# A change to a kernel

A Trainium2 kernel in Tile. Each change is traced through the code before it is run; then its result is given, and at the end why.

## The inputs

From the reference program:

~~~python
D_MODEL = 1024
BATCH = 1
SEQ = 256
DEPTH = 2
GRID_W = 64
CTX_LEN = 256
EPS = 1e-6
MIX_W = D_MODEL
S5_W = D_MODEL // 4
S5_GROUP = 16
S5_GROUPS = S5_W // S5_GROUP
S5_STATE = 64
MLA_V = 64
MLA_W = D_MODEL // 2
MLA_HEADS = MLA_W // MLA_V
MLA_NOPE = 64
MLA_ROPE = 32
MLA_Q_RANK = 384
MLA_KV_RANK = 256
MLA_SCALE = 1.0 / math.sqrt(MLA_NOPE + MLA_ROPE)
ROPE_BASE = 10000.0
Q_BLOCK = 128
HY_W = D_MODEL // 4
HY_ORDER = 2
HY_POS_EMB = 33
HY_FILTER_W = 64
HY_MIN_DECAY = math.log(1e-2) / 1.5
HY_MAX_DECAY = math.log(1e-2) / 0.3
P_IN = S5_W + MLA_Q_RANK + MLA_KV_RANK + MLA_ROPE + 3 * HY_W
MOE_GROUPS = 4
MOE_PER_GROUP = 8
MOE_EXPERTS = MOE_GROUPS * MOE_PER_GROUP
MOE_TOP_K = 2
MOE_HIDDEN = 512
MOE_BLOCK = 256
kernel_name = 'hybrid_s5_mla_hyena_hmoe_diffusion'
~~~

The reference program's inputs, by name, type and shape:

~~~text
x: float32 [1, 256, 1024]
c: float32 [1, 1024]
ctx: float32 [1, 256, 1024]
c_ctx: float32 [1024]
ada_w: float32 [2, 1024, 6144]
ada_b: float32 [2, 6144]
norm1_g: float32 [2, 1024]
norm2_g: float32 [2, 1024]
w_in: float32 [2, 1024, 1696]
s5_lambda_re: float32 [2, 2, 16, 64]
s5_lambda_im: float32 [2, 2, 16, 64]
s5_log_dt: float32 [2, 2, 16]
s5_b_re: float32 [2, 2, 16, 64, 16]
s5_b_im: float32 [2, 2, 16, 64, 16]
s5_c_re: float32 [2, 2, 16, 16, 64]
s5_c_im: float32 [2, 2, 16, 16, 64]
s5_d: float32 [2, 256]
s5_glu_w: float32 [2, 256, 256]
mla_q_norm_g: float32 [2, 384]
mla_kv_norm_g: float32 [2, 256]
mla_w_uq: float32 [2, 384, 768]
mla_w_ukv: float32 [2, 256, 1024]
hy_short_w: float32 [2, 3, 768]
hy_short_b: float32 [2, 768]
hy_f_w1: float32 [2, 33, 64]
hy_f_b1: float32 [2, 64]
hy_f_w2: float32 [2, 64, 64]
hy_f_b2: float32 [2, 64]
hy_f_w3: float32 [2, 64, 1024]
hy_f_b3: float32 [2, 1024]
hy_f_freq: float32 [2, 2, 64]
hy_bias: float32 [2, 2, 256]
mix_norm_g: float32 [2, 1024]
w_out: float32 [2, 1024, 1024]
moe_w_group: float32 [2, 1024, 4]
moe_w_expert: float32 [2, 1024, 32]
moe_w1: float32 [2, 32, 1024, 512]
moe_w3: float32 [2, 32, 1024, 512]
moe_w2: float32 [2, 32, 512, 1024]
final_g: float32 [1024]
~~~

## The kernel

This version passes the check below. Parts that the changes do not touch are left out, as marked.

~~~python
import math
from contextlib import ExitStack
import numpy as np
import concourse.bass as bass
import concourse.tile as tile
from concourse import mybir
F32 = mybir.dt.float32
F32R = mybir.dt.float32r
BF = mybir.dt.bfloat16
I32 = mybir.dt.int32
AF = mybir.ActivationFunctionType
OP = mybir.AluOpType
AX = mybir.AxisListType
D = 1024
NT = 512
NS = 256
KD = 8
EPS = 1e-6
HEADS = 8
SCALE = 1.0 / math.sqrt(96.0)
NE = 32
CAP = 64
MAGIC = 12582912.0
INV2PI = 1.0 / (2.0 * math.pi)
C1 = 6.28125
C2 = 2.0 * math.pi - 6.28125
PI_CLIP = 3.1415925
BIG = 1.0e30
NPAGE = 44
NEARLY = 5
NFIRST, NSTEP, NLAST, NAHEAD = 26, 1, 10, 6
PLAN = [
    {'lag': 2, 'ts': True, 'vs': False, 'nbank': (3, 3, 2), 'kvs': True,
     'qs': True, 'ps': True, 'order': 'ahsd', 'na': 1, 'ro': 2,
     'la': 2, 'early': (0, 0), 'late': False, 'eo': 3, 'ao': 5,
     'tok': (4, 1, 8, 8), 'mid': 1, 'first': 'rdca', 'pump': 24, 'sq': 3},
    {'lag': 2, 'ts': True, 'vs': True, 'nbank': (3, 3, 2), 'kvs': True,
     'qs': True, 'ps': False, 'order': 'ahsd', 'na': 1, 'ro': 2,
     'la': 3, 'early': (16, 2), 'late': False, 'eo': 3, 'ao': 3,
     'tok': (4, 1, 8, 8), 'mid': 2, 'first': 'acrd', 'pump': 16, 'sq': 3},
]
FIN = {1: 2, 3: 2, 5: 2, 7: 2}
CP_ADAB, CP_N1, CP_N2, CP_QG, CP_KVG, CP_MIX, CP_SW, CP_SB, CP_D = 0, 48, 56, 64, 67, 69, 77, 95, 101
CP_W = 105
def seg(s):
    return slice(s * NS, (s + 1) * NS)
def weave(*gens):
    gens = [g if isinstance(g, tuple) else (g, 1) for g in gens]
    while gens:
        left = []
        for g, n in gens:
            for _ in range(n):
                if next(g, gens) is gens:
                    break
            else:
                left.append((g, n))
        gens = left
def build(tc, A, dbg=None):
# ... lines 59 to 61 left out
    cpool = ctx.enter_context(tc.tile_pool(name="cpool", bufs=1))
    pool = ctx.enter_context(tc.tile_pool(name="pages", bufs=NPAGE))
    PS = [None]
# ... lines 65 to 67 left out
    def uid(n):
        cnt[0] += 1
        return f"{stage[0]}{n}_{cnt[0]}"
    def cons(shape, dt=F32, tag=None):
        t = uid(tag or "c")
        return cpool.tile(shape, dt, name=t, tag=t)
    def bank(p=128, n=512, side=False):
        k = min(int(side), 2)
        return PS[0].tile([p, n], F32, name=uid("b"), tag=("ps", "pa", "pd")[k], bufs=plan[0]["nbank"][k])
    def page(dt=F32):
        return pool.tile([128, 1024], dt, name=uid("pg"), tag="pg")
    def halves(w=512):
        rest = []
        def half(dt=F32):
            if not rest:
                p = page()
                rest.extend(p[:, c:c + w] for c in range(1024 - w, -1, -w))
            t = rest.pop()
            return t if dt is F32 else t.bitcast(dt)
        return half
    def load(src, p=128, dt=F32):
        t = page(dt)
        n = 1
        for k in src.shape[1:]:
            n *= k
        d = t[:p, :n]
        nc.sync.dma_start(d if dt is F32 else d.bitcast(F32), src.rearrange("p a b -> p (a b)") if len(src.shape) == 3 else src)
        return t
    def act(out, in_, f, **kw):
        nc.scalar.activation(out, in_, f, **kw)
    def copy(j, out, in_):
        (nc.vector.tensor_copy if j % 2 else nc.scalar.copy)(out, in_)
    cT = cons([128, KD, 2], tag="cT")
    nc.sync.dma_start(cT, A["cT"])
# ... lines 102 to 120 left out
    xT = cons([128, KD, NT], tag="xT")
    def ada_part(i, part, early=False):
        def named(f):
            st_, stage[0] = stage[0], "ADA"
            r = f()
            stage[0] = st_
            return r
        half = halves()
        ws = []
        if early:
            ws = [named(lambda: load(A["adaw"][i, part, k])) for k in range(KD)]
            yield
        b = named(lambda: [bank(side=2), bank(side=2)])
        for k in range(KD):
            w = ws.pop(0) if early else named(lambda: load(A["adaw"][i, part, k]))
            q = k % 4
            for h in range(2):
                nc.tensor.matmul(b[h][32 * q:32 * q + 32, :], cact[:, k, :], w[:, h * 512:(h + 1) * 512],
                                 start=(k < 4), stop=(k >= 4), tile_position=(0, 32 * q))
            if k % 4 == 3:
                yield
        m = mods[i][:, part * 8:part * 8 + 8, :]
        for h in range(2):
            s = named(half)
            copy(h if not early else 0, s, b[h])
            o = named(lambda: bank(side=2))
            for c in range(4):
# ... lines 148 to 151 left out
        if part in (1, 4):
# ... lines 153 to 156 left out
    def add_square(acc, t, half):
        sq = half()[:, 0:t.shape[-1]]
        act(sq, t, AF.Square)
        if len(acc) > 1:
            nc.vector.tensor_add(acc[0], acc[0], acc.pop())
        acc.append(sq)
    def rstd_columns(acc, nch, n, b, early=0):
        nt = n // 128
        for j, sq in enumerate(acc):
            for t in range(nt):
                nc.tensor.matmul(b[:, 2 * t:2 * t + 2], sq[:, t * 128:(t + 1) * 128], ones2,
                                 start=(j == 0 and t == 0), stop=(j == len(acc) - 1 and t == nt - 1))
        r = cpool.tile([128, 4], F32, name=uid("rs"), tag="rs", bufs=4)
        act(r[:, 0:nt], b[:, 0:2 * nt:2], AF.Sqrt, scale=1.0 / nch, bias=epsT)
        nc.vector.reciprocal(r[:, 0:nt], r[:, 0:nt])
        return r
    def rstd_of(tiles, nch, n=NT, side=False, acc=None):
        if acc is None:
            half, acc = halves(), []
            for t in tiles:
                add_square(acc, t, half)
        r = rstd_columns(acc, nch, n, bank(side=side))
        b = bank(n=n, side=side)
        for t in range(n // 128):
            nc.tensor.transpose(b[:, t * 128:(t + 1) * 128], r[:, t:t + 1].to_broadcast([128, 128]), ident)
        return b
    def scaled(dst, k, rstd, As, s0):
        o = s0 * NS
        for s in range(s0, 2):
            c = slice(s * NS - o, (s + 1) * NS - o)
            nc.vector.scalar_tensor_tensor(dst[:, c], xT[:, k, seg(s)], As[:, k, s:s + 1], rstd[:, c],
                                           op0=OP.mult, op1=OP.mult)
    nsplit = [0]
    def split(lo, hi, full, eng=None):
        act(hi, full, AF.Copy)
        if eng is None:
            nsplit[0] += 1
            eng = nc.gpsimd if nsplit[0] % 2 else nc.vector
        eng.tensor_sub(lo, full, hi.bitcast(F32))
    def sin_reduced(k, x):
        nc.vector.tensor_scalar(k, x, INV2PI, MAGIC, op0=OP.mult, op1=OP.add)
        nc.vector.tensor_scalar(k, k, MAGIC, None, op0=OP.subtract)
        nc.vector.scalar_tensor_tensor(x, k, -C1, x, op0=OP.mult, op1=OP.add)
        nc.vector.scalar_tensor_tensor(x, k, -C2, x, op0=OP.mult, op1=OP.add)
        nc.vector.tensor_scalar(x, x, PI_CLIP, -PI_CLIP, op0=OP.min, op1=OP.max)
    class Stream:
        def __init__(self, i):
            self.src = [A["w13"][i, e, k] if k < KD else A["w2"][i, e, k - KD] for e in range(NE) for k in range(KD + 4)]
            self.pages, self.used, self.limit = [], 0, 0
        def pump(self, limit=None):
            self.limit = self.limit if limit is None else limit
            while len(self.pages) < min(len(self.src), self.used + self.limit):
                self.pages.append(load(self.src[len(self.pages)]))
        def next(self):
            if self.used:
                self.pages[self.used - 1] = None
            self.pump()
            self.used += 1
            return self.pages[self.used - 1]
    class MixerWeights:
        def __init__(self, i):
            self.todo = [A["win"][i, m] for m in range(13)] + [A["ukv"][i, k] for k in range(2)]
            self.todo += [A["uq"][i, k] for k in range(3)] + [A["wout"][i, m] for m in range(KD)]
            self.ready = []
        def ahead(self, n, eng=None):
            while self.todo and len(self.ready) < n:
                w = load(self.todo.pop(0))
                wh, wl = page(F32R), page(F32R)
                split(wl, wh, w, eng)
                self.ready.append((wh, wl))
        def next(self, n=2):
            self.ahead(1)
            w = self.ready.pop(0)
            self.ahead(n)
            return w
    mixer_weights = [MixerWeights(i) for i in range(2)]
    def layer_weights(i):
        V = {}
        chp = chps[i]
        cut = []
        def small(shape):
            n = 1
            for d_ in shape[1:]:
                n *= d_
            if not cut or cut[1] + n > 1024:
                cut[:] = [page(), 0]
            t = cut[0][:shape[0], cut[1]:cut[1] + n]
            cut[1] += n
            if len(shape) == 2:
                return t
            names = "abc"[:len(shape) - 1]
            return t.rearrange("p (%s) -> p %s" % (" ".join(names), " ".join(names)), **dict(zip(names, shape[1:])))
        X = {}
        def start_s5():
            stage[0] = "S5a"
            lam = small([128, 3, 16])
            nc.sync.dma_start(lam, A["s5lam"][i])
            sp = load(A["s5bc"][i])
            br, bi, cr, ci = (sp[:, j * 256:(j + 1) * 256].rearrange("p (g h) -> p g h", h=16) for j in range(4))
            eye = small([128, 16])
            nc.sync.dma_start(eye, A["eye16"])
            X.update(lam=lam, br=br, bi=bi, cr=cr, ci=ci, eye=eye)
            yield
# ... lines 260 to 273 left out
        def unit(e):
            nc.vector.tensor_mul(X["usq"][:, 0:2], e, e)
            nc.vector.tensor_add(X["usq"][:, 2], X["usq"][:, 0], X["usq"][:, 1])
            nc.vector.tensor_scalar(X["usq"][:, 2], X["usq"][:, 2], -0.5, 1.5, op0=OP.mult, op1=OP.add)
            nc.vector.tensor_mul(e, e, X["usq"][:, 2:3].to_broadcast([128, 2, 16]))
        def powers():
# ... lines 280 to 298 left out
            P = small([128, 2, 9, 16])
# ... lines 300 to 324 left out
            B = Bt[:, 0:512].rearrange("p (r g h) -> p r g h", r=2, g=16)
# ... lines 326 to 346 left out
            PR = small([128, 2, 8, 16])
            nc.vector.tensor_copy(PR[0:64], P[0:64, :, 1:9])
            nc.vector.tensor_copy(PR[64:128], P[64:128, :, 8:0:-1])
            PV = small([128, 2, 8, 16])
# ... lines 351 to 359 left out
                def v4(t):
                    return t.rearrange("p (g e h) -> p g e h", g=4, h=16)
# ... lines 362 to 374 left out
        def s5_drive_matrices():
            stage[0] = "S5a"
            half, hv = halves(), halves()
            M = [[half() for _ in range(4)] for _ in range(2)]
# ... lines 379 to 391 left out
        def s5_rotation():
            stage[0] = "S5r"
            E = small([128, 6, 2, 16])
            mag = X["mag"]
            def square(d, a):
                nc.vector.tensor_mul(X["usq"][:, 0:2], a, a)
                nc.vector.scalar_tensor_tensor(d[:, 1], a[:, 0], 2.0, a[:, 1], op0=OP.mult, op1=OP.mult)
                nc.vector.tensor_sub(d[:, 0], X["usq"][:, 0], X["usq"][:, 1])
# ... lines 400 to 412 left out
            T = [page(), page()]
# ... lines 414 to 498 left out
        def s5_readout_matrices():
            stage[0] = "S5a"
            half, hv = halves(), halves()
            R = V["R"] = [[half() for _ in range(4)] for _ in range(2)]
# ... lines 503 to 508 left out
            KT = page()
            BM = [[half(), half()], [half(), half()]]
# ... lines 511 to 549 left out
            W = V["W"] = [page(), page()]
# ... lines 551 to 559 left out
    V_ = [layer_weights(i) for i in range(2)]
    class Router:
        def __init__(self, i):
            self.i, self.s0 = i, i
            self.n = NT - i * NS
            self.nt = self.n // 128
            self.seg = [(i * NS + 128 * t) // NS for t in range(self.nt)]
# ... lines 567 to 598 left out
        def channel(self, k):
            stage[0] = "ROUT"
            i, s0, n = self.i, self.s0, self.n
            c0 = s0 * NS
            x = xT[:, k, c0:]
            add_square(self.acc, x, self.sq)
            xa = self.xs()
            for s in range(s0, 2):
                c = slice(s * NS - c0, (s + 1) * NS - c0)
                act(xa[:, c], x[:, c], AF.Copy, scale=A2s[i][:, k, s:s + 1])
            self.xa.append(xa)
        def products(self, k):
            stage[0] = "ROUT"
            for t in range(self.nt):
                nc.tensor.matmul(self.lg[:, t * 36:(t + 1) * 36], xT[:, k, self.s0 * NS + t * 128:self.s0 * NS + (t + 1) * 128], self.rw[self.seg[t]][:, k],
                                 start=(k == 0 and t == 0), stop=(k == KD - 1 and t == self.nt - 1))
        def logits(self):
            stage[0] = "ROUT"
            self.r = rstd_columns(self.acc, D, self.n, bank())
            return self.lg
# ... lines 619 to 640 left out
        def rests(self):
            stage[0] = "ROUT"
            for n, (t, c, o) in enumerate(self.full):
                (nc.vector if n % PLAN[self.i]["tok"][2] < PLAN[self.i]["tok"][3] else nc.gpsimd).tensor_sub(
                    self.hL[t][:, c], o, self.hH[t][:, c].bitcast(F32))
    def mixer(i, acc):
# ... lines 647 to 653 left out
        PS[0] = mctx.enter_context(tc.tile_pool(name=f"ps{i}", bufs=1, space=bass.MemoryType.PSUM))
        xctx = ExitStack()
        mx = xctx.enter_context(tc.tile_pool(name=f"mx{i}", bufs=1))
        V = V_[i]
# ... lines 658 to 663 left out
        hH, hL = [], []
        def inputs(k, rstd1):
            stage[0] = "INP"
            p = page()
            t = V["ht"]()
            scaled(t, k, rstd1, A1, 0)
            hh, hl = p[:, 0:512].bitcast(F32R), p[:, 512:1024].bitcast(F32R)
            for s in range(2):
                act(hh[:, seg(s)], t[:, seg(s)], AF.Identity, bias=mod[:, k, s:s + 1])
                nc.vector.scalar_tensor_tensor(hl[:, seg(s)], t[:, seg(s)], mod[:, k, s:s + 1],
                                               hh[:, seg(s)].bitcast(F32), op0=OP.add, op1=OP.subtract)
            hH.append(hh)
            hL.append(hl)
        ahead, weights = mixer_weights[i].ahead, mixer_weights[i].next
        def mm3(b, k, wk, c0, first, last):
            (wh, w), c = wk, slice(k * 128, (k + 1) * 128)
            for n, (a_, b_) in enumerate(((wh, hH), (wh, hL), (w, hH))):
                nc.tensor.matmul(b, a_[:, c], b_[k][:, c0:], start=(first and n == 0), stop=(last and n == 2))
        def project(m, c0=0):
            w = weights(pl["la"])
            b = bank(n=NT - c0, side=pl["ps"] and m % 2)
            for k in range(KD):
                mm3(b, k, w, c0, k == 0, k == KD - 1)
            return b
        def s5_chunks(u):
# ... lines 689 to 703 left out
            U = [half(), half()]
# ... lines 705 to 711 left out
        def Ug(g):
            o = (g % 4) * 128 + (g // 8) * 64
            return V["U"][(g % 8) // 4][:, o:o + 64]
        def s5_scan():
            T, rho = V["rot"], V["rho"]
            Sc = V["Sc"] = [page(), page()]
            for g8 in range(2):
# ... lines 719 to 721 left out
                D_ = [Dr[:, 0:512], Dr[:, 512:1024]]
# ... lines 723 to 738 left out
                G = [Gp[:, 0:512], Gp[:, 512:1024]]
                X = [x[:, 0:512], x[:, 512:1024]]
# ... lines 741 to 761 left out
        def Wg(g):
            j = (g % 4) * 4 + g // 4
            return V["W"][j // 8][:, (j % 8) * 128:(j % 8 + 1) * 128]
# ... lines 765 to 858 left out
        def normed(tiles, g0, r):
            out = []
            half = halves(tiles[0].shape[1])
            for m, t in enumerate(tiles):
                hi, lo = half(F32R), half(F32R)
                g = chp[:, g0 + m:g0 + m + 1]
                nc.vector.scalar_tensor_tensor(t, t, g, r, op0=OP.mult, op1=OP.mult)
                split(lo, hi, t, nc.vector)
                out.append((hi, lo))
            return out
        def three(w, x):
            (wh, wl), (xh, xl) = w, x
            return ((wh, xh), (wh, xl), (wl, xh))
        def kv_norm():
            stage[0] = "QKV"
            V["kvn"] = normed(V["kv"], CP_KVG, rstd_of(V["kv"], 256))
            yield
        def q_norm():
            stage[0] = "QKV"
            V["cqn"] = normed(V["cq"], CP_QG, rstd_of(V["cq"], 384, nq))
            yield
# ... lines 880 to 910 left out
        def queries():
# ... lines 912 to 916 left out
            yield
            def up(c0, n=nq, c=slice(0, nq)):
                b = bank(n=n, side=pl["qs"] and c0 // 128 % 2)
                for k in range(3):
                    for j, (a_, x_) in enumerate(three(uq[k], cqn[k])):
                        nc.tensor.matmul(b, a_[:, c0:c0 + 128], x_[:, c], start=(k == 0 and j == 0), stop=(k == 2 and j == 2))
                return b
# ... lines 924 to 946 left out
        def attention():
# ... lines 948 to 950 left out
            def scores(h):
                stage[0] = "ATT"
                half = halves()
                st = mx.tile([128, 4, 4], F32, name=uid("st"), tag="st", bufs=5)
# ... lines 955 to 1025 left out
        def hyena():
# ... lines 1027 to 1029 left out
            FX = load(A["FX"])
            Fx, IF = FX[:, 0:512], FX[:, 512:1024]
            hx = halves(nq)
            def blk(t, n):
                return t[:, n * 128:(n + 1) * 128]
            def sv(t, w=256):
                return t.rearrange("p (s c) -> p s c", c=w)
# ... lines 1037 to 1057 left out
            for o_ in range(2):
                Y = [[], []]
                for r in range(2):
                    stage[0] = "HY"
                    half = halves(nq)
                    X = []
# ... lines 1064 to 1067 left out
                    def kb(t):
                        return t[:, None, o_ * 256:o_ * 256 + 256].to_broadcast([128, nsg, 256])
# ... lines 1070 to 1129 left out
        def chain(*gens):
            for g in gens:
                yield from g
# ... lines 1133 to 1135 left out
            def squares():
                half = halves()
                for k in range(KD):
                    add_square(acc, xT[:, k, :], half)
                    yield
# ... lines 1141 to 1174 left out
        Y = []
        def merged(tl, n, o_, acc=None):
            stage[0] = "OUT"
            r = rstd_of(tl, n, nq, acc=acc)
            for j, (hi, lo) in enumerate(normed(tl, CP_MIX + o_, r)):
                Y.append((o_ + j, hi, lo))
            yield
        router = Router(i)
        def ada_rest():
            for p in parts:
                yield from ada_part(*p)
                if p == (i, 4):
                    router.start()
                    yield
        def s5_end():
            yield from s5_readout()
            yield from merged(V["ytl"], 256, 0)
        def hyena_end():
            yield from hyena()
            yield from merged(V["hz"][4:6], 256, 6)
        last = dict(a=lambda: chain(tail, attention()), h=hyena_end, s=s5_end, d=ada_rest)
        weave(*((last[c](), pl["na"] if c == "a" else 1) for c in pl["order"]))
        ahead(pl["ao"])
        weave(merged(ymla, 512, 2, msq))
        stage[0] = "OUT"
        def out_matmuls(w, b, ns):
            for n in ns:
                k, yh, yl = Y[n]
                c = slice(k * 128, (k + 1) * 128)
                for j, (a_, y_) in enumerate(three(w, (yh, yl))):
                    nc.tensor.matmul(b, a_[:, c], y_, start=(n == 0 and j == 0), stop=(n == KD - 1 and j == 2))
        last_part = iter(()) if pl["late"] else ada_part(i, 5, True)
        next(last_part, None)
# ... lines 1208 to 1233 left out
    def moe(i, pctx, router, ws, last_part):
# ... lines 1235 to 1238 left out
        nt = n // 128
        mctx = ExitStack()
        mo = mctx.enter_context(tc.tile_pool(name=f"mo{i}", bufs=1))
        stage[0] = "ROUT"
        half = halves()
        def keep(shape, dt=F32):
            t = uid("k")
            return mo.tile(shape, dt, name=t, tag=t)
        arena = page()
        used = [0]
        def sc(*shape):
            k = nt
            for d_ in shape:
                k *= d_
            t = arena[:, used[0]:used[0] + k]
            used[0] += k
            if len(shape) == 1:
                return t.rearrange("p (t a) -> p t a", t=nt)
            return t.rearrange("p (t a b) -> p t a b", t=nt, a=shape[0])
        ws.pump(max(PLAN[i]["pump"], ws.limit))
        lg = router.logits()
        L = sc(36)
# ... lines 1261 to 1266 left out
        def first_max(v, w, onehot, m):
            nc.vector.tensor_reduce(m, v, axis=AX.X, op=OP.max)
            nc.vector.tensor_tensor(onehot, v, m.to_broadcast([128, nt, w]), op=OP.is_equal)
            nc.vector.tensor_mul(onehot, onehot, desc[:, None, 0:w].to_broadcast([128, nt, w]))
            d = sc(1)
            nc.vector.tensor_reduce(d, onehot, axis=AX.X, op=OP.max)
            nc.vector.tensor_tensor(onehot, onehot, d.to_broadcast([128, nt, w]), op=OP.is_equal)
        next(last_part, None)
        stage[0] = "ROUT"
# ... lines 1276 to 1291 left out
        maskb = mo.tile([128, nt, NE], BF, name=uid("mb"), tag="mb")
        gob = go[:, :, :, None].to_broadcast([128, nt, 4, 8])
        nc.vector.tensor_mul(maskb.rearrange("p t (g e) -> p t g e", g=4), gob, mk8[:, :, None, :].to_broadcast([128, nt, 4, 8]))
        b = bank()
        for t in range(nt):
            for j in range(t + 1):
                nc.tensor.matmul(b[:, t * NE:(t + 1) * NE], triu if j == t else onesb, maskb[:, j, :],
                                 start=(j == 0), stop=(j == t))
        pos = keep([128, nt, NE])
        nc.vector.scalar_tensor_tensor(pos, b[:, 0:nt * NE].rearrange("p (t e) -> p t e", e=NE), 1.0, maskb,
                                       op0=OP.add, op1=OP.mult)
        hH, hL = router.hH, router.hL
        G_, X_, info_, Y_, GT_ = {}, {}, {}, {}, {}
        def choose(q):
            G_[q] = page(F32R)[:, 0:nt * 4 * CAP].rearrange("p (t e c) -> p t e c", t=nt, e=4)
            nc.vector.tensor_tensor(G_[q], iotaN[:, None, None, 1:CAP + 1].to_broadcast([128, nt, 4, CAP]),
                                    pos[:, :, 4 * q:4 * q + 4, None].to_broadcast([128, nt, 4, CAP]), op=OP.is_equal)
            xp = [page().rearrange("p (e k c) -> p e k c", e=2, k=KD) for _ in range(2)]
            X_[q] = [xp[e // 2][:, e % 2] for e in range(4)]
        stage[0] = "MOE"
        choose(0)
        router.rests()
        ge, gs = sc(4), sc(1)
        nc.gpsimd.tensor_sub(ge, gl, gm.to_broadcast([128, nt, 4]))
        act(ge, ge, AF.Exp)
        nc.vector.tensor_reduce(gs, ge, axis=AX.X, op=OP.add)
        gw = sc(1)
        nc.vector.reciprocal(gw, gs)
        g1, g2 = sc(1), sc(1)
        nc.gpsimd.tensor_sub(g2, v2, v1)
        act(g2, g2, AF.Exp)
# ... lines 1323 to 1334 left out
        for t in range(nt):
            nc.tensor.matmul(b[:, 0:NE], onesb, maskb[:, t, :], start=(t == 0), stop=(t == nt - 1))
        nm = NT // CAP - 1
        over = half()[:, 0:NE * (1 + nm)].rearrange("p (e m) -> p e m", e=NE)
        nc.vector.tensor_tensor(over[:, :, 1:], b[:, 0:NE, None].to_broadcast([128, NE, nm]),
                                iotaN[:, None, CAP:NT:CAP].to_broadcast([128, NE, nm]), op=OP.is_gt)
        nb = keep([128, 2, NE])
        nc.vector.tensor_reduce(nb[:, 0, :, None], over[:, :, 1:], axis=AX.X, op=OP.add)
        nc.vector.tensor_tensor_scan(nb[:, 1], ones2[:, 0:1].to_broadcast([128, NE]), nb[:, 0], 0.0, OP.mult, OP.add)
        items = keep([1, 1], I32)
        if i == 0:
            nc.vector.tensor_scalar(items, nb[0:1, 1, NE - 1:NE], -1.0, 0.0, op0=OP.add, op1=OP.max)
        else:
            nc.vector.tensor_copy(items, nb[0:1, 1, NE - 1:NE])
        aux = keep([128, nt, NE, 4], F32R)
        nc.vector.memset(aux[:, :, :, 3].bitcast(F32), 0.0)
        nc.vector.tensor_copy(aux[:, :, :, 0], tokid[:, 0:nt, None].to_broadcast([128, nt, NE]))
        nc.vector.tensor_copy(aux[:, :, :, 1], gatef)
        nc.vector.tensor_sub(aux[:, :, :, 2], gatef, aux[:, :, :, 1].bitcast(F32))
        gp = (nt * 4 * CAP + 1023) // 1024
        most = NPAGE - 2 * nt - gp - 2
        ws.pump(most)
        pctx.close()
        px = mctx.enter_context(tc.tile_pool(name=f"px{i}", bufs=1, space=bass.MemoryType.PSUM, reuse_waits="tile"))
        def wk(shape, tag, bufs, dt=F32):
            return mo.tile(shape, dt, name=uid(tag), tag=tag, bufs=bufs)
        def pb(tag, bufs=1, p=128, k=512):
            return px.tile([p, k], F32, name=uid(tag), tag=tag, bufs=bufs)
        def first_half(X, w13, before=None):
            b = pb("p13", 1 + i)
            for k in range(KD):
                if before:
                    before(k)
                w = next(w13)
                for h in range(2):
                    nc.tensor.matmul(b[64 * h:64 * h + 64, :], X[:, k, :], w[:, h * 512:(h + 1) * 512],
                                     start=(k == 0), stop=(k == KD - 1), tile_position=(0, 64 * h))
            return b
        def swiglu(b, h_):
            act(h_, b[:, 0:256], AF.Silu)
            nc.vector.tensor_mul(h_, h_, b[:, 256:512])
        def ready_sqrt(h_):
            act(item, h_[:, 0:1], AF.Sqrt, scale=0.0, bias=epsT)
        def turn(h_, hT):
            b = pb("pT")
            for j in range(2):
                nc.tensor.transpose(b[:, j * 128:(j + 1) * 128], h_[:, j * 128:(j + 1) * 128], ident)
            nc.vector.tensor_copy(hT, b[:, 0:256].rearrange("p (a b) -> p a b", a=2))
        def second_half(hT, w2):
            b = pb("pY")
            for k in range(4):
                w = next(w2)
                for h in range(2):
                    nc.tensor.matmul(b[64 * h:64 * h + 64, :], hT[:, k % 2, (k // 2) * 64:(k // 2) * 64 + 64],
                                     w[:, h * 512:(h + 1) * 512], start=(k == 0), stop=(k == 3),
                                     tile_position=(0, 64 * h))
            return b
        def slot_info(b, G, ax):
            for t in range(nt):
                nc.tensor.matmul(b[:, 0:ax.shape[2] * 4], G[t], ax[:, t].rearrange("p e c -> p (e c)"),
                                 start=(t == 0), stop=(t == nt - 1))
            return b
        def residual(b, k):
            for s in range(s0, 2):
                nc.vector.scalar_tensor_tensor(xT[:, k, seg(s)], b[:, s * NS - c0:(s + 1) * NS - c0],
                                               mod[:, 40 + k, s:s + 1], xT[:, k, seg(s)], op0=OP.mult, op1=OP.add)
        NQ = NE // 4
        stage[0] = "MOE"
        gb = [None]
        def gather(q, k2, part=(0, 1)):
            G, X4 = G_[q], X_[q]
            if 0 in part:
                gb[0] = pb("pC", 2) if q == 0 and k2 % 3 else pb("pG", 2 - (i == 0))
            b = gb[0]
            for kk in part:
                k = k2 * 2 + kk
                for t in range(nt):
                    for j, hs in enumerate((hH, hL)):
                        nc.tensor.matmul(b[:, kk * 256:(kk + 1) * 256], hs[t][:, k * 128:(k + 1) * 128],
                                         G[:, t].rearrange("p e c -> p (e c)"),
                                         start=(t == 0 and j == 0), stop=(t == nt - 1 and j == 1))
            if 1 not in part:
                return
            bv = b.rearrange("p (k e c) -> p k e c", k=2, e=4)
            for e in range(4):
                (nc.vector.tensor_copy if e % 2 else nc.scalar.copy)(X4[e][:, k2 * 2:k2 * 2 + 2, :], bv[:, :, e])
        def info(q):
            b = pb("pG", 2 - (i == 0))
            for pr_ in range(2):
                p = 2 * q + pr_
                slot_info(b[:, 8 * pr_:], [G_[q][:, t, 2 * pr_:2 * pr_ + 2, :].rearrange("p e c -> p (e c)") for t in range(nt)],
                          aux[:, :, 2 * p:2 * p + 2, :])
            for pr_ in range(2):
                o = 8 * pr_
                idx = wk([128, 1], "idx", 4)
                nc.vector.tensor_copy(idx, b[:, o:o + 1])
                wt = wk([128, 4], "wt", 4)
                for j in range(2):
                    own, oth = slice(64 * j, 64 * j + 64), slice(64 - 64 * j, 128 - 64 * j)
                    nc.vector.tensor_copy(wt[own, 2:3], b[own, o + 4 * j + 1:o + 4 * j + 2])
                    nc.vector.tensor_add(wt[own, j:j + 1], wt[own, 2:3], b[own, o + 4 * j + 2:o + 4 * j + 3])
                    nc.vector.tensor_copy(wt[oth, j:j + 1], wt[own, j:j + 1])
                info_[2 * q + pr_] = (idx, wt)
        def combine(p, ks, rows=slice(0, 128)):
            for k in ks:
                b = pb("pC", 2)[:, 0:n]
                for j in range(2):
                    nc.tensor.matmul(b, Y_[p][j][rows, k * 128:(k + 1) * 128], GT_[p][rows], start=(j == 0), stop=(j == 1))
                residual(b, k)
        def combine_last(p, rows=slice(0, 128)):
            acc, tags = [], (("pC", 2), ("pC", 2), ("pG", 2 - (i == 0)), ("pY", 1), ("p13", 1 + i))
            for k in range(KD + 2):
                if k < KD:
                    b = pb(*tags[k % 5])[:, 0:n]
                    for j in range(2):
                        nc.tensor.matmul(b, Y_[p][j][rows, k * 128:(k + 1) * 128], GT_[p][rows], start=(j == 0), stop=(j == 1))
                    if k in (0, 2, 4):
                        o = squares()[:, 0:n]
                        for s in range(s0, 2):
                            c = slice(s * NS - c0, (s + 1) * NS - c0)
                            act(o[:, c], b[:, c], AF.Copy, scale=mod[:, 40 + k, s:s + 1])
                        nc.gpsimd.tensor_add(xT[:, k, c0:], xT[:, k, c0:], o)
# ... lines 1457 to 1461 left out
            return acc
        def scaled_result(Y, b, wt, rows_of):
            for h in range(2):
                rows = slice(64 * h, 64 * h + 64)
                yh = Y[0][rows_of, h * 512:(h + 1) * 512]
                act(yh, b[rows], AF.Copy, scale=wt[rows])
                nc.vector.scalar_tensor_tensor(Y[1][rows_of, h * 512:(h + 1) * 512], b[rows], wt[rows], yh.bitcast(F32),
                                               op0=OP.mult, op1=OP.subtract)
        def extra_choose(item):
            sel = page()
            le = sel[:, 256:256 + NE]
            nc.vector.tensor_scalar(le, nb[:, 1], item, None, op0=OP.is_le)
            ei = wk([128, 4], "ei", 1)
            nc.vector.tensor_reduce(ei[:, 0:1], le, axis=AX.X, op=OP.add)
            ereg = wk([1, 1], "ereg", 1, I32)
            nc.vector.tensor_scalar(ereg, ei[0:1, 0:1], float(NE - 1), None, op0=OP.min)
            nc.vector.tensor_mul(le, le, nb[:, 0])
            nc.vector.tensor_reduce(ei[:, 1:2], le, axis=AX.X, op=OP.add)
            nc.vector.tensor_scalar(ei[:, 1:2], ei[:, 1:2], -1.0, item, op0=OP.mult, op1=OP.add)
            nc.vector.tensor_scalar(ei[:, 1:2], ei[:, 1:2], 1.0, float(CAP), op0=OP.add, op1=OP.mult)
            oh = sel[:, 256 + NE:256 + 2 * NE]
            nc.vector.tensor_scalar(oh, iotaN[:, 0:NE], ei[:, 0:1], None, op0=OP.is_equal)
            pv = sel[:, 0:nt * NE].rearrange("p (t e) -> p t e", t=nt)
            nc.vector.tensor_mul(pv, pos, oh[:, None, :].to_broadcast([128, nt, NE]))
            pm = wk([128, nt, 1], "pm", 1)
            nc.vector.tensor_reduce(pm, pv, axis=AX.X, op=OP.add)
            nc.vector.tensor_scalar(pm, pm, ei[:, 1:2], None, op0=OP.subtract)
            av = sel[:, 512:512 + nt * 4 * NE].rearrange("p (t c e) -> p t c e", t=nt, c=4)
            nc.vector.tensor_mul(av, aux.bitcast(F32).rearrange("p t e c -> p t c e"),
                                 oh[:, None, None, :].to_broadcast([128, nt, 4, NE]))
            ax = wk([128, nt, 4], "ax", 1, F32R)
            af = wk([128, nt, 4], "af", 1)
            nc.vector.tensor_reduce(af[:, :, :, None], av, axis=AX.X, op=OP.add)
            nc.vector.tensor_copy(ax, af)
            G1 = page(F32R)[:, 0:nt * 2 * CAP].rearrange("p (t a c) -> p t a c", t=nt, a=2)
            nc.vector.tensor_tensor(G1, iotaN[:, None, None, 1:CAP + 1].to_broadcast([128, nt, 2, CAP]),
                                    pm[:, :, :, None].to_broadcast([128, nt, 2, CAP]), op=OP.is_equal)
            return ereg, G1, ax
        def extra_weights(ereg):
            ev = nc.values_load(ereg, engines=[mybir.EngineType.SP], min_val=0, max_val=NE - 1)
            return [A["w13"][i][bass.ds(ev, 1), k].rearrange("a p b -> (a p) b") for k in range(KD)] + [
                A["w2"][i][bass.ds(ev, 1), k].rearrange("a p b -> (a p) b") for k in range(4)]
        def extra_gather(G1, ax):
            xt, X = page(), page()[:, 0:512].rearrange("p (k c) -> p k c", k=KD)
            for c in range(2):
                bx = pb("pC", 2)[0:CAP]
                for t in range(nt):
                    for j, hs in enumerate((hH, hL)):
                        nc.tensor.matmul(bx, G1[:, t, 0], hs[t][:, c * 512:(c + 1) * 512], start=(t == 0 and j == 0),
                                         stop=(t == nt - 1 and j == 1))
                copy(c, xt[0:CAP, c * 512:(c + 1) * 512], bx)
            bx = pb("pG", 2 - (i == 0))
            for k in range(KD):
                nc.tensor.transpose(bx[:, k * CAP:(k + 1) * CAP], xt[0:CAP, k * 128:(k + 1) * 128], ident[0:CAP, 0:CAP])
            nc.vector.tensor_copy(X, bx.rearrange("p (k c) -> p k c", k=KD))
            b = slot_info(pb("pG", 2 - (i == 0)), [G1[:, t].rearrange("p a c -> p (a c)") for t in range(nt)], ax[:, :, None, :])
            inf1 = wk([128, 4], "inf1", 1)
            nc.vector.tensor_copy(inf1[:, 0:1], b[:, 0:1])
            nc.vector.tensor_copy(inf1[:, 2:3], b[:, 1:2])
            nc.vector.tensor_add(inf1[:, 1:2], inf1[:, 2:3], b[:, 2:3])
            return X, inf1
        def extra_result(b, inf1):
            Y_[-1] = [page(F32R) for _ in range(2)]
            scaled_result(Y_[-1], b, inf1[:, 1:2], slice(0, CAP))
            GT_[-1] = wk([128, n], "GT", 2, F32R)
            nc.vector.tensor_scalar(GT_[-1][0:CAP], iotaN[0:CAP, 0:n], inf1[0:CAP, 0:1], None, op0=OP.is_equal)
        squares = halves()
        item = keep([128, 1])
        def next_weights():
            V = V_[1]
            V["bank"] = lambda: pb("pX", 2)
            for name in ("spectrum", "powers", "readout", "drive"):
                for _ in V[name]():
                    stage[0] = "MOE"
                    yield
        ahead = next_weights() if i == 0 else iter(())
        pages = iter(ws.next, None)
        with tc.manual_schedule():
            gather(0, 0)
            gather(0, 1)
            for e in range(NE):
                q, r4, p, r = e // 4, e % 4, e // 2, e % 2
                if i == 0 and e in (NAHEAD - 4, NAHEAD - 1):
                    weave(V_[1]["start_spectrum" if e < NAHEAD - 1 else "start_s5"]())
                    stage[0] = "MOE"
                held = gp + (4 if e < 2 else 6)
                ws.pump(most - held if i or e < 2 else max(NLAST, min(most - held, NFIRST - NSTEP * e)))
                if e and r4 == 0 and q + 1 < NQ:
                    choose(q + 1)
                b = first_half(X_[q][r4], pages, None if e else lambda k: gather(0, k // 2 + 1) if k in (2, 4) else None)
                if e == 0:
                    choose(1)
                    info(0)
                h_ = wk([128, 256], "h", 1)
                swiglu(b, h_)
                if i and e == NE - 1:
                    ready_sqrt(h_)
                more = q + 1 < NQ
                if more:
                    gather(q + 1, r4, (0,))
                if p:
                    combine(p - 1, [4 * r])
                hT = wk([128, 2, 128], "hT", 1)
                turn(h_, hT)
                if more:
                    gather(q + 1, r4, (1,))
                if p:
                    combine(p - 1, [4 * r + 1])
                if e >= NAHEAD:
                    next(ahead, None)
                stage[0] = "MOE"
                b = second_half(hT, pages)
                if r == 0:
                    Y_[p] = [page(F32R) for _ in range(2)]
                idx, wt = info_[p]
                scaled_result(Y_[p], b, wt[:, r:r + 1], slice(64 * r, 64 * r + 64))
                if more and r4 == 3:
                    info(q + 1)
                if p:
                    combine(p - 1, range(4 * r + 2, 4 * r + 4))
                if r == 1:
                    GT_[p] = wk([128, n], "GT", 2, F32R)
                    nc.vector.tensor_scalar(GT_[p], iotaN[:, 0:n], idx, None, op0=OP.is_equal)
                if e >= NAHEAD:
                    next(ahead, None)
                stage[0] = "MOE"
                if i == 0 and e == NE - 8:
                    ereg, G1, ax = extra_choose(0.0)
                if i == 0 and e == NE - 4:
                    ws.src += extra_weights(ereg)
                if i == 0 and e == NE - 2:
                    X1, inf1 = extra_gather(G1, ax)
            last = NE // 2 - 1
# ... lines 1595 to 1597 left out
            if i == 0:
                b = first_half(X1, pages)
                h_ = wk([128, 256], "h", 1)
                swiglu(b, h_)
                ready_sqrt(h_)
                combine(last, range(0, 3))
                hT = wk([128, 2, 128], "hT", 1)
                turn(h_, hT)
                combine(last, range(3, 6))
                b = second_half(hT, pages)
                mixer_weights[1].ahead(NEARLY)
                extra_result(b, inf1)
                combine(last, range(6, KD))
            stage[0] = "MOE"
            acc = combine_last(-1, slice(0, CAP)) if i == 0 else combine_last(last)
        nc.vector.memset(item, 0.0 if i == 0 else -1.0)
        with tc.For_i(0, nc.values_load(items, min_val=0, max_val=2 * NT // CAP), 1):
            nc.vector.tensor_scalar(item, item, 1.0, None, op0=OP.add)
            ereg, G1, ax = extra_choose(item)
            ring = [page() for _ in range(4)]
            def refilled():
                for k, src in enumerate(extra_weights(ereg)):
                    nc.sync.dma_start(ring[k % 4], src)
                    yield ring[k % 4]
            w = refilled()
            X1, inf1 = extra_gather(G1, ax)
            h_ = wk([128, 256], "h", 1)
            hT = wk([128, 2, 128], "hT", 1)
            swiglu(first_half(X1, w), h_)
            turn(h_, hT)
            extra_result(second_half(hT, w), inf1)
            combine(-1, range(KD), slice(0, CAP))
            sq = page()[:, 0:n]
            for k in range(KD):
# ... lines 1632 to 1635 left out
        return acc
    iotaN = cons([128, NT], tag="iotaN")
    nc.gpsimd.iota(iotaN, pattern=[[1, NT]], base=0, channel_multiplier=0, allow_small_or_imprecise_dtypes=True)
    triu = cons([128, 128], BF, tag="triu")
    onesb = cons([128, 128], BF, tag="onesb")
    desc = cons([128, 8], tag="desc")
    tokid = cons([128, 4], tag="tokid")
    def routing_constants():
        trf = page()
        nc.sync.dma_start(trf[:, 0:128], A["triu"])
        nc.vector.tensor_copy(triu, trf[:, 0:128])
        nc.vector.memset(onesb, 1.0)
        nc.sync.dma_start(desc, A["desc"])
        nc.sync.dma_start(tokid, A["tokid"])
# ... lines 1650 to 1656 left out
    with tc.tile_pool(name="fin", bufs=1) as fin, tc.tile_pool(name="fp", bufs=1, space=bass.MemoryType.PSUM) as PS[0]:
        r = rstd_of(None, D, NS, acc=acc)
        fg = fin.tile([128, KD], F32, name="fg", tag="fg")
        nc.sync.dma_start(fg, A["fg"])
        o = fin.tile([128, KD, NS], F32, name="fo", tag="fo")
# ... lines 1662 to 1667 left out
def prep(inputs):
# ... lines 1669 to 1671 left out
    def pk(a):
        return a.reshape(a.shape[:-1] + (a.shape[-1] // 128, 128))
# ... lines 1674 to 1696 left out
    def ch(a):
        return a.reshape(2, -1, 128).transpose(0, 2, 1)
# ... lines 1699 to 1703 left out
    def dp(a):
        return a.reshape(2, 2, 16, 64, -1).transpose(0, 1, 3, 2, 4).reshape(2, 128, -1)
# ... lines 1706 to 1733 left out
    IF = Fx.reshape(128, 4, 128).transpose(2, 1, 0).reshape(128, 512) / 256
    o["FX"] = c(np.concatenate([Fx, IF], 1).astype(np.float32))
    rows = np.repeat(z(4), 64).astype(np.float32)
    colv = np.tile(z(64), 4).astype(np.float32)
# ... lines 1738 to 1743 left out
    o["rope"] = c(np.stack([np.tile(np.cos(an), (4, 1)), np.tile(sg * np.sin(an), (4, 1))], 1).astype(np.float32))
# ... lines 1745 to 1751 left out
_KSCR = (2, 16, 4, 960)
def kernel(**inputs):
# ... lines 1754 to 1757 left out
    for name, a in prep(inputs).items():
        arrays["in_" + name] = a
        A[name] = nc.dram_tensor("in_" + name, a.shape, F32, kind="ExternalInput").ap()
    A["out"] = nc.dram_tensor("out_0", (128, KD, NS), F32, kind="ExternalOutput").ap()
    A["kscr"] = nc.dram_tensor("kscr", _KSCR, F32, kind="Internal").ap()
# ... lines 1763 to 1768 left out
~~~

## The check

Each version is built for the chip and then run in the instruction-level simulator with its race detector on. The run must end, and the outputs must be finite and agree with the reference within bounds. A version can fail by a data race, a semaphore race, a deadlock, NaN or inf, wrong values, a read of memory that it has not written, or a refusal by the build. The simulator fills memory that was never written with NaN and refuses most reads of bytes that still belong to an earlier tile. Tile gives a tile its slot at its first write; tiles of one tag take their slots in the order in which the code first writes them, while other ready work may be reordered; a deadlock over slots is found when the kernel is built.

## Change 1, to the kernel above

~~~diff
--- before.py
+++ after.py
@@ -28,7 +28,7 @@
 BIG = 1.0e30
 NPAGE = 44
 NEARLY = 5
-NFIRST, NSTEP, NLAST, NAHEAD = 26, 1, 10, 6
+NFIRST, NSTEP, NLAST, NAHEAD = 23, 1, 7, 6
 PLAN = [
     {'lag': 2, 'ts': True, 'vs': False, 'nbank': (3, 3, 2), 'kvs': True,
      'qs': True, 'ps': True, 'order': 'ahsd', 'na': 1, 'ro': 2,
@@ -1302,12 +1302,14 @@
                                        op0=OP.add, op1=OP.mult)
         hH, hL = router.hH, router.hL
         G_, X_, info_, Y_, GT_ = {}, {}, {}, {}, {}
-        def choose(q):
-            G_[q] = page(F32R)[:, 0:nt * 4 * CAP].rearrange("p (t e c) -> p t e c", t=nt, e=4)
-            nc.vector.tensor_tensor(G_[q], iotaN[:, None, None, 1:CAP + 1].to_broadcast([128, nt, 4, CAP]),
-                                    pos[:, :, 4 * q:4 * q + 4, None].to_broadcast([128, nt, 4, CAP]), op=OP.is_equal)
-            xp = [page().rearrange("p (e k c) -> p e k c", e=2, k=KD) for _ in range(2)]
-            X_[q] = [xp[e // 2][:, e % 2] for e in range(4)]
+        def choose(o):
+            G_[o] = []
+            for t in range(0, nt, 2):
+                g = page(F32R).rearrange("p (t e c) -> p t e c", t=2, e=8)
+                nc.vector.tensor_tensor(g, iotaN[:, None, None, 1:CAP + 1].to_broadcast([128, 2, 8, CAP]),
+                                        pos[:, t:t + 2, 8 * o:8 * o + 8, None].to_broadcast([128, 2, 8, CAP]), op=OP.is_equal)
+                G_[o] += [g[:, 0], g[:, 1]]
+            X_[o] = [page().rearrange("p (e k c) -> p e k c", e=2, k=KD) for _ in range(4)]
         stage[0] = "MOE"
         choose(0)
         router.rests()
@@ -1351,7 +1353,7 @@
         nc.vector.tensor_copy(aux[:, :, :, 0], tokid[:, 0:nt, None].to_broadcast([128, nt, NE]))
         nc.vector.tensor_copy(aux[:, :, :, 1], gatef)
         nc.vector.tensor_sub(aux[:, :, :, 2], gatef, aux[:, :, :, 1].bitcast(F32))
-        gp = (nt * 4 * CAP + 1023) // 1024
+        gp = nt // 2
         most = NPAGE - 2 * nt - gp - 2
         ws.pump(most)
         pctx.close()
@@ -1398,43 +1400,34 @@
             for s in range(s0, 2):
                 nc.vector.scalar_tensor_tensor(xT[:, k, seg(s)], b[:, s * NS - c0:(s + 1) * NS - c0],
                                                mod[:, 40 + k, s:s + 1], xT[:, k, seg(s)], op0=OP.mult, op1=OP.add)
-        NQ = NE // 4
+        NO = NE // 8
         stage[0] = "MOE"
-        gb = [None]
-        def gather(q, k2, part=(0, 1)):
-            G, X4 = G_[q], X_[q]
-            if 0 in part:
-                gb[0] = pb("pC", 2) if q == 0 and k2 % 3 else pb("pG", 2 - (i == 0))
-            b = gb[0]
-            for kk in part:
-                k = k2 * 2 + kk
-                for t in range(nt):
-                    for j, hs in enumerate((hH, hL)):
-                        nc.tensor.matmul(b[:, kk * 256:(kk + 1) * 256], hs[t][:, k * 128:(k + 1) * 128],
-                                         G[:, t].rearrange("p e c -> p (e c)"),
-                                         start=(t == 0 and j == 0), stop=(t == nt - 1 and j == 1))
-            if 1 not in part:
-                return
-            bv = b.rearrange("p (k e c) -> p k e c", k=2, e=4)
-            for e in range(4):
-                (nc.vector.tensor_copy if e % 2 else nc.scalar.copy)(X4[e][:, k2 * 2:k2 * 2 + 2, :], bv[:, :, e])
-        def info(q):
+        def gather(o, k):
+            b = pb("pC", 2) if o == 0 and k % 3 else pb("pG", 2 - (i == 0))
+            for t in range(nt):
+                for j, hs in enumerate((hH, hL)):
+                    nc.tensor.matmul(b, hs[t][:, k * 128:(k + 1) * 128], G_[o][t].rearrange("p e c -> p (e c)"),
+                                     start=(t == 0 and j == 0), stop=(t == nt - 1 and j == 1))
+            bv = b.rearrange("p (a e c) -> p a e c", a=4, e=2)
+            for a in range(4):
+                (nc.vector.tensor_copy if a % 2 else nc.scalar.copy)(X_[o][a][:, :, k], bv[:, a])
+        def info(o):
             b = pb("pG", 2 - (i == 0))
-            for pr_ in range(2):
-                p = 2 * q + pr_
-                slot_info(b[:, 8 * pr_:], [G_[q][:, t, 2 * pr_:2 * pr_ + 2, :].rearrange("p e c -> p (e c)") for t in range(nt)],
+            for a in range(4):
+                p = 4 * o + a
+                slot_info(b[:, 8 * a:], [G_[o][t][:, 2 * a:2 * a + 2, :].rearrange("p e c -> p (e c)") for t in range(nt)],
                           aux[:, :, 2 * p:2 * p + 2, :])
-            for pr_ in range(2):
-                o = 8 * pr_
-                idx = wk([128, 1], "idx", 4)
-                nc.vector.tensor_copy(idx, b[:, o:o + 1])
-                wt = wk([128, 4], "wt", 4)
-                for j in range(2):
-                    own, oth = slice(64 * j, 64 * j + 64), slice(64 - 64 * j, 128 - 64 * j)
-                    nc.vector.tensor_copy(wt[own, 2:3], b[own, o + 4 * j + 1:o + 4 * j + 2])
-                    nc.vector.tensor_add(wt[own, j:j + 1], wt[own, 2:3], b[own, o + 4 * j + 2:o + 4 * j + 3])
-                    nc.vector.tensor_copy(wt[oth, j:j + 1], wt[own, j:j + 1])
-                info_[2 * q + pr_] = (idx, wt)
+            bv = b[:, 0:32].rearrange("p (a j c) -> p a j c", a=4, j=2)
+            idx = wk([128, 4], "idx", 2)
+            nc.vector.tensor_copy(idx, bv[:, :, 0, 0])
+            wt = wk([128, 3, 4], "wt", 2)
+            for j in range(2):
+                own, oth = slice(64 * j, 64 * j + 64), slice(64 - 64 * j, 128 - 64 * j)
+                nc.vector.tensor_copy(wt[own, 2], bv[own, :, j, 1])
+                nc.vector.tensor_add(wt[own, j], wt[own, 2], bv[own, :, j, 2])
+                nc.vector.tensor_copy(wt[oth, j], wt[own, j])
+            for a in range(4):
+                info_[4 * o + a] = (idx[:, a:a + 1], [wt[:, j, a:a + 1] for j in range(2)])
         def combine(p, ks, rows=slice(0, 128)):
             for k in ks:
                 b = pb("pC", 2)[:, 0:n]
@@ -1540,31 +1533,30 @@
             gather(0, 0)
             gather(0, 1)
             for e in range(NE):
-                q, r4, p, r = e // 4, e % 4, e // 2, e % 2
+                o, r8, p, r = e // 8, e % 8, e // 2, e % 2
                 if i == 0 and e in (NAHEAD - 4, NAHEAD - 1):
                     weave(V_[1]["start_spectrum" if e < NAHEAD - 1 else "start_s5"]())
                     stage[0] = "MOE"
-                held = gp + (4 if e < 2 else 6)
+                held = gp + (5 if e < 2 else 9)
                 ws.pump(most - held if i or e < 2 else max(NLAST, min(most - held, NFIRST - NSTEP * e)))
-                if e and r4 == 0 and q + 1 < NQ:
-                    choose(q + 1)
-                b = first_half(X_[q][r4], pages, None if e else lambda k: gather(0, k // 2 + 1) if k in (2, 4) else None)
+                more = r8 > 3 and o + 1 < NO
+                if r8 == 4 and more:
+                    choose(o + 1)
+                b = first_half(X_[o][r8 // 2][:, r8 % 2], pages, None if e else lambda k: gather(0, k + 2) if k + 2 < KD else None)
                 if e == 0:
-                    choose(1)
                     info(0)
                 h_ = wk([128, 256], "h", 1)
                 swiglu(b, h_)
                 if i and e == NE - 1:
                     ready_sqrt(h_)
-                more = q + 1 < NQ
                 if more:
-                    gather(q + 1, r4, (0,))
+                    gather(o + 1, 2 * r8 - 8)
                 if p:
                     combine(p - 1, [4 * r])
                 hT = wk([128, 2, 128], "hT", 1)
                 turn(h_, hT)
                 if more:
-                    gather(q + 1, r4, (1,))
+                    gather(o + 1, 2 * r8 - 7)
                 if p:
                     combine(p - 1, [4 * r + 1])
                 if e >= NAHEAD:
@@ -1574,9 +1566,9 @@
                 if r == 0:
                     Y_[p] = [page(F32R) for _ in range(2)]
                 idx, wt = info_[p]
-                scaled_result(Y_[p], b, wt[:, r:r + 1], slice(64 * r, 64 * r + 64))
-                if more and r4 == 3:
-                    info(q + 1)
+                scaled_result(Y_[p], b, wt[r], slice(64 * r, 64 * r + 64))
+                if more and r8 == 7:
+                    info(o + 1)
                 if p:
                     combine(p - 1, range(4 * r + 2, 4 * r + 4))
                 if r == 1:
~~~

### Trace

1. Hunks in order.
- Constants: NFIRST 26→23, NLAST 10→7; they cap the weight prefetch in tag "pg".
- `choose`: 8 experts per group; nt/2 F32R pages for G and four X pages, tag "pg".
- `gp = nt // 2`.
- `gather(o, k)`: one whole PSUM bank ("pC" or "pG") per k; four copies into `X_[o][a][:, :, k]`.
- `info(o)`: four slot groups in one "pG" bank; `idx` [128,4] and `wt` [128,3,4] with bufs 2.
- Loop: new `held`, new `more`, moved `choose`, gathers and `info`; `wt[r]`.

2. Shapes and legality. Layer 0 has nt=4, layer 1 nt=2, so `t:t+2` stays in range. `g` is 2·8·64=1024 columns, one page. The gather's moving operand is 8·64=512 columns, exactly one bank. Column e·64+c with e=2a+e' matches `"p (a e c)"`. Destination `X_[o][a][:, :, k]` is [128,2,64], as is `bv[:, a]`. Expert e reads `X_[o][r8 // 2][:, r8 % 2]`, and `pos[..., 8*o:8*o+8]` puts expert 8o+r8 there. The `is_equal` has two SBUF inputs, both starting at partition 0, and writes an F32R page consumed as F32R.

3. Is each k gathered before it is read? For e=0, `gather(0,0)` and `gather(0,1)` precede the loop; `before(k)` adds k+2, so 2..7 come two steps ahead of their matmul. For later groups r8=4..7 gives k=(0,1),(2,3),(4,5),(6,7), complete at e=7 before e=8 reads `X_[1]`. At e=23 group 3 is complete; for o=3 `more` is false.

4. Banks for o=0: k=0,3,6 use "pG", the rest "pC" (2 slots). In layer 0 "pG" has one slot; gather 3 needs the copies of gather 0, which depend only on earlier matmuls. No tag or bufs count in PSUM changes. ScalarE and VectorE copy from the same bank; Tile's overlap tracking serializes two engines on one bank within a tile.

5. `info`: groups a=0..3 write columns 8a..8a+7, each opened by `start=(t == 0)`. The Trainium skill, PSUM — Partial Sum Buffer, states that a first matmul clears bits, not data, over the bank, and that matmuls complete in program order. Each group closes at t=nt−1 before the next opens, so finished sums survive. `bv[:, :, 0, 0]` is column 8a, as the old `b[:, o:o+1]`. That column holds token ids for expert 2p. For partitions 64..127 (slots of expert 2p+1) it is Σ G·aux[e=2p,0], and `aux[:, :, :, 0]` is `tokid` for every expert, so the id is right. Columns 8a+4j+1 and +2 match the old offsets. `wt[own,2]` is written before its add; `wt[:,0]` and `wt[:,1]` get both halves. The add has one PSUM input.

6. Slots of `idx` and `wt`: `info(o+1)` is written at r8=7 after `scaled_result`, while `idx` of group o is still read by the `GT_` line below it. Two slots hold both; group o−1 finished at e=8o−1. No cycle arises.

7. Page budget before the loop. `ws.pump(most)` loads `most = NPAGE - 2*nt - gp - 2`. Layer 1: old gp=1, new gp=1, most=37. Layer 0: old gp=1, most=33; new gp=2, most=32, and G takes the extra page. X pages get slots only at first write, so up to here the count is unchanged: hH/hL 2nt pages, G, and 2 others (`arena` and the `half` page). Sum for layer 1: 4+1+2+37=44, the pool is full if all are live. Their further readers are partly left out.

8. At e=0, can the X pages get slots? `gather(0,0)` writes all four X pages at k=0, before any `first_half` matmul has consumed a weight page. In the old code gather(0,0) wrote two X pages at this point. Those two fitted: the "−2" covers either X itself or `arena` and `half`, which are dead by then. Either way the printed budget shows 2 slots beside 2nt+gp+most. The new code needs 4 with the same "−2".

9. Is the limit actually `most` pages loaded? `pump` loads while `len(pages) < used + limit`; used=0, so 37 pages (layer 1) or 32 (layer 0) are issued in code order before `gather(0,0)`. The later `ws.pump(most - held)` at e=0 lowers the limit but unloads nothing. Tag "pg" tiles are first written in code order, so the weight loads take slots before X. Count at the gather, layer 1: hH/hL 4 + G 1 + weights 37 = 42, leaving 2 for X if `arena`/`half` are released. The count of 4 for hH/hL rests on `2 * nt` in the budget; their allocation is left out, but each `hs[t]` is indexed to 1024 columns (`k*128`, k<8; `c*512`), a full page each. Layer 0: 8 + 2 + 32 = 42, the same 2 left.

10. Follow it. X[0] and X[1] take slots 43 and 44. The copy into X[2] needs a slot: weight page 0 is released only after `first_half` k=0, which reads `X_[0][0][:, 0][:, 0, :]`, written by copy a=0. That data is available, so is the matmul reachable? On TensorE the order under `tc.manual_schedule()` is gather(0,0), gather(0,1), gather(0,2) from `before(0)`, then the k=0 matmuls. gather 1 and gather 2 take the two "pC" slots, gather 0 holds "pG". None waits for copies, so k=0 runs and frees weight page 0. `ws.next` pumps first, with limit most−held (31 or 25), below what is loaded, so no new load takes the slot. X[2] gets it. This corrects the suspicion of step 8 in part.

11. X[3] needs a second slot. Next on TensorE: `before(1)` = gather(0,3) on "pG", then the k=1 matmuls that free page 1. Layer 1: "pG" has 2 slots, gather 3 proceeds. The k=1 matmul reads X[0] at k=1, copied on ScalarE after gather 0's a=2 copy, now unblocked. It runs, page 1 frees, X[3] is written by VectorE. Layer 0: "pG" has `2 - (i == 0)` = 1 slot. gather 3 needs gather 0's bank released, which needs copy a=3 into X[3], which needs a slot, which needs the k=1 matmuls queued behind gather 3. Free slots then: 44−8−2−31−3=0. The cycle closes in program order on TensorE.

12. What could open it? Fewer live pages than counted would, or reordering k=1 ahead of gather 3. The stream has 384 sources, so 32 are loaded. `router.xa` pages and layer-1 pages could only add. The bank-serialized ScalarE/VectorE copies tighten the chain further, since gather 1's copies may follow. The count has no margin.

13. Steady state, layer 1: limit 37−10=27; live 4+G 2+X up to 8+Y 4+27=45 at worst, but at r8=4 two old X pages are dead, giving 43. That fits.

14. Weighing. Indices, accumulation and values trace correctly. The unchanged "−2" against four X pages leaves layer 0 one slot short at e=0, with a single "pG" bank closing the cycle. The forecast is a slot deadlock found at build; a pass needs one more free page than counted.

Verdict before the run: it deadlocks (chance of passing: 36 in 100).

### Result

The version deadlocked.

~~~text
DeadlockException: Deadlock detected!
Tile MOEpG_635_3388 (needed by I-3389, InstMatmult from kernel.py::1409) is waiting for a slot of tag 'pG' of pool 'px0' (bufs=1); all of that tag's slots are held by MOEpG_631_3346.
Tile MOEpg_616_3283 (needed by I-3358, InstTensorCopy from kernel.py::1413) is waiting for a slot of tag 'pg' of pool 'pages' (bufs=44); all of that tag's slots are held by MOEpg_611_3276, MOEpg_612_3278, MOEpg_613_3280, MOEpg_614_3281, MOEpg_615_3282, ROUTpg_558_3072, ROUTpg_559_3074, ROUTpg_560_3076, ROUTpg_561_3078, ROUTpg_562_3080, ROUTpg_563_3082, ROUTpg_564_3084, ROUTpg_565_3086, ROUTpg_566_3088, ROUTpg_567_3090, ROUTpg_568_3092, ROUTpg_569_3094, ROUTpg_570_3096, ROUTpg_571_3098, ROUTpg_572_3100, ROUTpg_573_3102, ROUTpg_574_3104, ROUTpg_575_3106, ROUTpg_576_3108, ROUTpg_577_3110, ROUTpg_ [cut]
If the tiles on a line above must be live at the same time, raise bufs= for their tag or give some of them another tag.
  line 1755, in kernel: with tile.TileContext(nc, schedule_with_timeline_sim=True) as tc:
~~~

## Why change 1 failed

Another version passed the same check. Against the failing version:

~~~diff
--- before.py
+++ after.py
@@ -1354,7 +1354,7 @@
         nc.vector.tensor_copy(aux[:, :, :, 1], gatef)
         nc.vector.tensor_sub(aux[:, :, :, 2], gatef, aux[:, :, :, 1].bitcast(F32))
         gp = nt // 2
-        most = NPAGE - 2 * nt - gp - 2
+        most = NPAGE - 2 * nt - gp - 4
         ws.pump(most)
         pctx.close()
         px = mctx.enter_context(tc.tile_pool(name=f"px{i}", bufs=1, space=bass.MemoryType.PSUM, reuse_waits="tile"))
@@ -1537,7 +1537,7 @@
                 if i == 0 and e in (NAHEAD - 4, NAHEAD - 1):
                     weave(V_[1]["start_spectrum" if e < NAHEAD - 1 else "start_s5"]())
                     stage[0] = "MOE"
-                held = gp + (5 if e < 2 else 9)
+                held = gp + (3 if e < 2 else 7)
                 ws.pump(most - held if i or e < 2 else max(NLAST, min(most - held, NFIRST - NSTEP * e)))
                 more = r8 > 3 and o + 1 < NO
                 if r8 == 4 and more:
~~~

The cause is the unchanged "- 2" in `most = NPAGE - 2 * nt - gp - 2`. It reserved slots for the two X pages of the old `choose`, and the new `choose` makes four. The deciding rule comes from the code and the message: a tile waits for a free slot of its tag.

In layer 0, hH/hL 8 + G 2 + weights 32 = 42 of 44 slots. X[0] and X[1] fill the pool. The k=0 matmuls free one weight page, which X[2] takes.

The copy into X[3] (MOEpg_616_3283, likely; its holders begin with five MOE pages, likely two G and three X) then waits for a "pg" slot. Its source bank MOEpG_631_3346 is the only "pG" slot, since `2 - (i == 0)` is 1. `gather(0, 3)` (MOEpG_635_3388) waits for that bank, and the k=1 matmuls that would free another page stand behind it.

The first hunk makes the reserve 4: 8 + 2 + 30 + 4 = 44, so all four X pages fit before any weight is consumed. This cures the cycle. The second hunk lowers `held` by 2, leaving `most - held` unchanged.

On a chip. The build stops while the instructions are being ordered, so no program exists and nothing reaches a chip.

The trace in hindsight. Step 11 decided it: one "pG" slot in layer 0, 44−8−2−31−3=0 free pages, and gather 3 ahead of the k=1 matmuls. Step 4 is false where it says that the copies of gather 0 depend only on earlier matmuls: each also needs a free "pg" slot for the X page it first writes, and in layer 0 the copy into X[3] had none. Step 11 puts this right. The message settles step 12's doubts: the pool was full, and the k=1 matmuls were not moved ahead of gather 3. Steps 7 to 9 rested on left-out lines for the hH/hL page count and for the release of `arena` and the `half` page. Step 13's steady-state sum was an estimate; the passing version keeps the limit of 27 (35−8). No second fault was named.

To carry over. When a change raises the number of pool tiles first written before a prefetch begins to drain, recount the reserve in the prefetch budget against `bufs`. Then check whether a single-slot PSUM tag puts the instruction that would free a slot behind the one that waits for it.
